# A change to a kernel

A Trainium2 kernel in raw Bass. Each change is traced through the code before it is run; then its result is given, and at the end why.

## The inputs

From the reference program:

~~~python
D_MODEL = 2048
BATCH = 1
SEQ = 256
DEPTH = 1
DEC_BATCH = 8
DEC_SEQ = 8
PAST_LEN = 2048
PAGE_SIZE = 128
D_MIX = 2 * D_MODEL
D_SSM = D_MIX // 2
D_CONV = D_MIX - D_SSM
SSD_HEAD_DIM = 64
SSD_HEADS = D_SSM // SSD_HEAD_DIM
SSD_GROUPS = 4
SSD_REP = SSD_HEADS // SSD_GROUPS
SSD_STATE = 128
SSD_CONV_W = 4
SSD_CHUNK = 128
D_XBC = D_SSM + 2 * SSD_GROUPS * SSD_STATE
CONF_CONV_W = 31
D_FF = 4 * D_MODEL
Z_END = D_SSM
XBC_END = Z_END + D_XBC
DT_END = XBC_END + SSD_HEADS
N_IN = DT_END + 2 * D_CONV
EPS = 1e-6
kernel_name = "hymba_ssd_conformer_sandwich_decoder_step"
_drawn_inputs = setup_inputs
def setup_inputs(seed: int = 0) -> dict:
    key = jax.random.key(seed)
    ks = jax.random.split(key, 24)
    nrm = lambda k, s, sc: jax.random.normal(k, s, jnp.float32) * sc
    dt0 = jnp.exp(jax.random.uniform(ks[8], (DEPTH, SSD_HEADS), jnp.float32) * (math.log(0.1) - math.log(0.001)) + math.log(0.001))
    dt_bias = dt0 + jnp.log(-jnp.expm1(-dt0))
    a_log = jnp.log(jax.random.uniform(ks[9], (DEPTH, SSD_HEADS), jnp.float32, 1.0, 16.0))
    return {
        "x_prompt": nrm(ks[0], (BATCH, SEQ, D_MODEL), 1.0),
        "x_sample": nrm(ks[1], (DEC_BATCH, DEC_SEQ, D_MODEL), 1.0),
        "state_ssm": nrm(ks[2], (DEPTH, DEC_BATCH, SSD_HEADS, SSD_HEAD_DIM, SSD_STATE), 0.3),
        "state_ssd_conv": nrm(ks[3], (DEPTH, DEC_BATCH, SSD_CONV_W - 1, D_XBC), 1.0),
        "state_conformer_conv": nrm(ks[4], (DEPTH, DEC_BATCH, CONF_CONV_W - 1, D_CONV), 0.5),
        "w_in": nrm(ks[5], (DEPTH, D_MODEL, N_IN), D_MODEL ** -0.5),
        "ssd_conv_w": nrm(ks[6], (DEPTH, SSD_CONV_W, D_XBC), SSD_CONV_W ** -0.5),
        "ssd_conv_b": nrm(ks[7], (DEPTH, D_XBC), 0.02),
        "dt_bias": dt_bias,
        "a_log": a_log,
        "d_skip": 1.0 + nrm(ks[10], (DEPTH, SSD_HEADS), 0.1),
        "ssd_norm_w": 1.0 + nrm(ks[11], (DEPTH, D_SSM), 0.05),
        "conf_conv_w": nrm(ks[12], (DEPTH, CONF_CONV_W, D_CONV), CONF_CONV_W ** -0.5),
        "conf_conv_b": nrm(ks[13], (DEPTH, D_CONV), 0.02),
        "conf_norm_w": 1.0 + nrm(ks[14], (DEPTH, D_CONV), 0.05),
        "conf_norm_b": nrm(ks[15], (DEPTH, D_CONV), 0.02),
        "w_out": nrm(ks[16], (DEPTH, D_MIX, D_MODEL), D_MIX ** -0.5),
        "norm_pre_mix": 1.0 + nrm(ks[17], (DEPTH, D_MODEL), 0.05),
        "norm_post_mix": 1.0 + nrm(ks[18], (DEPTH, D_MODEL), 0.05),
        "norm_pre_mlp": 1.0 + nrm(ks[19], (DEPTH, D_MODEL), 0.05),
        "norm_post_mlp": 1.0 + nrm(ks[20], (DEPTH, D_MODEL), 0.05),
        "w_up": nrm(ks[21], (DEPTH, D_MODEL, D_FF), D_MODEL ** -0.5),
        "w_down": nrm(ks[22], (DEPTH, D_FF, D_MODEL), D_FF ** -0.5),
    }
def setup_inputs(seed=0):
    import zlib
    import numpy as np
    out = dict(_drawn_inputs(seed))
    spreads = {}
    factors = {'conf_conv_b': 3.335, 'conf_norm_b': 6.93}
    for name, (base, spread) in spreads.items():
        noise = np.random.default_rng([zlib.crc32(name.encode()), seed]).standard_normal(out[name].shape)
        drawn = base * np.exp(spread * noise) if base else spread * noise
        out[name] = __import__('jax').numpy.asarray(drawn.astype(out[name].dtype))
    for name, factor in factors.items():
        out[name] = (out[name] * factor).astype(out[name].dtype)
    return out
~~~

## The kernel

This version passes the check below. Parts that the changes do not touch are left out, as marked.

~~~python
from contextlib import ExitStack
import numpy as np
import concourse.bass as bass
from concourse import mybir
F32 = mybir.dt.float32
F32R = mybir.dt.float32r
BF16 = mybir.dt.bfloat16
ALU = mybir.AluOpType
ACT = mybir.ActivationFunctionType
ds = bass.ds
P = 128
D = 2048
NT = D // P
SEQ = 256
NB, DS = 8, 8
TOK = SEQ + NB * DS
HEADS, HD, GROUPS, STATE = 32, 64, 4, 128
D_XBC = D + 2 * GROUPS * STATE
NX = D_XBC // P
TAPS, XTAPS = 31, 4
HALO, XHALO = TAPS - 1, XTAPS - 1
# ... lines 22 to 27 left out
VLEN = PEXT + NB * SEXT
# ... lines 29 to 33 left out
R_CONV, R_CB, R_NW, R_NB, R_SSD, R_PREMIX, R_POSTMIX, R_PREMLP, R_POSTMLP, R_XW, R_XB, R_DSKIP = (
    1, 32, 33, 34, 35, 36, 37, 38, 39, 40, 44, 0)
NROW = 45
Q_DT, Q_GLU, Q_XBC, Q_Z, Q_WC, Q_WS, Q_MLP = 0, 1, 17, 29, 37, 45, 53
# ... lines 38 to 42 left out
class Steps:
    def __init__(self, sem):
        self.sem, self.at, self.made = sem, 0, 0
    def inc(self, ins):
        ins.then_inc(self.sem, 1)
        self.at = self.at + 1
        self.made += 1
        return self.at
    def enter(self, i, first, per):
        self.top, self.per, self.first = self.at, per, first
        self.at = (i - first) * per + self.top
        self.made = 0
    def leave(self, turns):
        assert self.made == self.per, (self.made, self.per)
        self.at = self.top + turns * self.per
def build(nc, x_prompt, x_sample, state_ssm, state_ssd_conv, state_conf, w_in, ssd_conv_w, ssd_conv_b,
# ... lines 59 to 61 left out
    with ExitStack() as ctx:
        def sem(name):
            return ctx.enter_context(nc.semaphore(name))
        slab = ctx.enter_context(nc.sbuf_tensor("slab", [P, 53200], F32, align_bytes=64))
        base = (int(nc.sbuf_base) - 53200 * 4)
        cursor = [0]
        def place(name, shape, dt=F32, at=None):
            size = int(np.prod(shape[1:])) * (2 if dt == BF16 else 4)
            size = -(-size // 32) * 8
            off = cursor[0] if at is None else at
            if at is None:
                cursor[0] += size
            assert off + size <= 53200, (name, off, size)
            return nc.alloc_sbuf_tensor_at(name, shape, dt, offset=base + 4 * off)
# ... lines 76 to 78 left out
        raw = place("raw", [P, 4, 4, 256])
        whi = place("whi", [P, 4, 4, 256], F32R)
        wlo = place("wlo", [P, 4, 4, 256], F32R)
        ar = cursor[0]
        cursor[0] += 22240
        vx = place("vx", [P, NT, VLEN], at=ar)
        xb = place("xb", [P, NX, TOK], at=ar + NT * VLEN)
# ... lines 86 to 89 left out
        sst = place("sst", [NB * XHALO, D_XBC], at=ar + 15360)
# ... lines 91 to 109 left out
        par = place("par", [P, NT, NROW])
        sw = place("sw", [P, NX, XTAPS + 1])
        ident = place("ident", [P, P])
# ... lines 113 to 125 left out
        sm = cursor[0]
        xs = place("xs", [P, NX, NB * XHALO])
        xe = place("xe", [P, 2, 2, XLEN])
        vst = place("vst", [P, 2, VNEW])
# ... lines 130 to 136 stand in the diff
        t1 = place("t1", [P, 2, TOK], at=sm + 4320)
        ss = place("ss", [P, 4], at=sm + 4960)
        diag = place("diag", [P, 3, P], at=sm + 4968)
        dsk = place("dsk", [1, HEADS], at=sm)
        hw = place("hw", [HEADS, 8, TOK], at=ar + 18432)
        hst = place("hst", [96, TOK], at=ar + 18432 + 8 * TOK)
        hb = place("hb", [HEADS, 3, TOK], BF16, at=ar + 18432 + 9 * TOK)
        wgt = place("wgt", [P, 2, TOK], at=sm)
        h0 = place("h0", [P, 2, NB, P], at=sm + 640)
        hout = place("hout", [P, NB, P], at=sm + 2688)
        ecb = place("ecb", [P, 192], at=sm + 3712)
# ... lines 148 to 151 left out
        sq2 = place("sq2", [P, 2, TOK], at=sm)
        acc2 = place("acc2", [P, 2, TOK], at=sm + 640)
        rh = place("rh", [P, 2, TOK], at=sm + 1280)
        hs = place("hs", [P, 2, TOK], at=sm + 1920)
        t4 = place("t4", [P, 4, TOK], at=sm + 2560)
# ... lines 157 to 163 stand in the diff
        act_step, dve_step, pool_step = sem("act_step"), sem("dve_step"), sem("pool_step")
        x_in = [sem(f"x_in{c}") for c in range(3)]
        dsk_in = sem("dsk_in")
        par_in, cst_in, sst_in, dcol_in = sem("par_in"), sem("cst_in"), sem("sst_in"), sem("dcol_in")
        consts = sem("consts")
        x_trans, x_copied, t1_done = sem("x_trans"), sem("x_copied"), sem("t1_done")
        par_trans, par_done = sem("par_trans"), sem("par_done")
        rms_root, diag_done, rb_mm, rb_done = sem("rms_root"), sem("diag_done"), sem("rb_mm"), sem("rb_done")
        cst_trans, cst_done, sst_trans, sst_done = (
            sem("cst_trans"), sem("cst_done"), sem("sst_trans"), sem("sst_done"))
        xt_stored, halo_zero = sem("xt_stored"), sem("halo_zero")
# ... lines 175 to 181 stand in the diff
            sem("mean_mm"), sem("mean_done"), sem("cent_done"), sem("sq_ready"), sem("sq_used"),
            sem("var_root"), sem("cn_done"), sem("silu_done"))
        bt_ready, bt_trans, btok_ready, bm_ready, cb_done = (
            sem("bt_ready"), sem("bt_trans"), sem("btok_ready"), sem("bm_ready"), sem("cb_done"))
        xst_ready, xtile_trans, xd_ready, seg_done, exp_done, mixw_done = (
            sem("xst_ready"), sem("xtile_trans"), sem("xd_ready"), sem("seg_done"), sem("exp_done"),
            sem("mixw_done"))
        h0_in = [sem("h0_in0"), sem("h0_in1")]
        h0_trans, h0t_ready, pstart_done, hts_ready = (
            sem("h0_trans"), sem("h0t_ready"), sem("pstart_done"), sem("hts_ready"))
        selt_ready = sem("selt_ready")
        ecb_mm, ecb_ready, st_done, hnew_done, pst_done, y_done, y_read, g_done = (
            sem("ecb_mm"), sem("ecb_ready"), sem("st_done"), sem("hnew_done"), sem("pst_done"),
            sem("y_done"), sem("y_read"), sem("g_done"))
        hout_out, pst_out = sem("hout_out"), sem("pst_out")
        gss_done, gn_mm, gn_root, gn_done = sem("gss_done"), sem("gn_mm"), sem("gn_root"), sem("gn_done")
        xr_in, acc_done, rms_mm, root2, rb2_done, t4_done, x1_done = (
            sem("xr_in"), sem("acc_done"), sem("rms_mm"), sem("root2"), sem("rb2_done"), sem("t4_done"),
            sem("x1_done"))
        rh_done, hs_done, hhi_done, hid_ready = sem("rh_done"), sem("hs_done"), sem("hhi_done"), sem("hid_ready")
        ot_trans, ot_copied, y_out, old_rows = sem("ot_trans"), sem("ot_copied"), sem("y_out"), sem("old_rows")
# ... lines 203 to 211 left out
        def v_sample1(t, lo, hi):
            return vx[:, t, PEXT:VLEN].rearrange("p (b j) -> p b j", b=NB)[:, :, lo:hi]
        def seqs(ap):
            return ap.rearrange("p (b j) -> p b j", b=NB)
# ... lines 216 to 218 left out
        @block.sync
        def _(sp):
            for c in range(2):
# ... lines 222 to 231 stand in the diff
            def body(mat, pair0, cols, i):
                for p in range(2):
                    for kq in range(4):
                        load(mat[:, 4 * kq:4 * kq + 4, ds(cols[p] , 256)], pair0 + 2 * i + p, kq)
            with sp.Fori(0, 8) as i:
# ... lines 237 to 254 left out
        def _(pool):
            st = Steps(pool_step)
            pool.dma_start(prow[R_CONV:R_CONV + TAPS, :], conf_conv_w[0]).then_inc(par_in, 16)
# ... lines 258 to 261 left out
            pool.dma_start(prow[R_XW:R_XW + XTAPS, :], ssd_conv_w[0, :, 0:D]).then_inc(par_in, 16)
            pool.dma_start(prow[R_XB:R_XB + 1, :], ssd_conv_b[:, 0:D]).then_inc(par_in, 16)
            pool.dma_start(dsk[:], d_skip).then_inc(dsk_in, 16)
            pool.dma_start(prow2[0:XTAPS, :], ssd_conv_w[0, :, D:D_XBC]).then_inc(par_in, 16)
            pool.dma_start(prow2[XTAPS:XTAPS + 1, :], ssd_conv_b[:, D:D_XBC]).then_inc(par_in, 16)
# ... lines 267 to 303 left out
            pool.affine_select(out=blk[:], in_=blk[:], compare_op=ALU.is_ge, fill=0.0, base=64 + DS - 1,
                               pattern=[[DS, NB]], channel_multiplier=-1).then_inc(consts, 1)
# ... lines 306 to 308 left out
            pool.dma_start(sst[:], state_ssd_conv[0].rearrange("b j d -> (b j) d")).then_inc(sst_in, 16)
            pool.dma_start(dcol[:, 0:1], dt_bias.rearrange("o h -> h o")).then_inc(dcol_in, 16)
            pool.dma_start(dcol[:, 1:2], a_log.rearrange("o h -> h o")).then_inc(dcol_in, 16)
            pool.dma_start(s_cc[0, :, 0:HALO - DS, :], state_conf[0, :, DS:HALO, :]).then_inc(old_rows, 16)
# ... lines 313 to 316 left out
            pool.memset(vx[:, :, 0:HALO], 0.0).then_inc(halo_zero, 1)
            def plain():
                pool.sem_inc(pool_turn, 1)
            def gather_v(i):
                pool.wait_ge(read_dve, i + 1)
                if not (isinstance(i, int) and i == 0):
                    pool.wait_ge(vt_done, i)
                plain()
                pool.tensor_copy(vst[:, :, 0:HALO], v_prompt(2 * i, 2, SEQ, PEXT))
                for n in range(2):
                    last = pool.tensor_copy(seqs(vst[:, n, HALO:VNEW]), v_sample1(2 * i + n, HALO, SEXT))
                last.then_inc(vst_ready, 1)
            def store_v(i):
                pool.wait_ge(vtok_ready, i + 1)
                pool.dma_start(p_cc[0, 0, :, ds(256 * i, 256)], vtok[0:HALO, :]).then_inc(vout, 16)
                pool.dma_start(s_cc[0, :, HALO - DS:HALO, ds(256 * i, 256)], vtok[HALO:VNEW, :]
                               ).then_inc(vout, 16)
            def sum_tile(j):
                pool.wait_ge(conv_turn, j + 2)
                pool.wait_ge(pool_step, st.at)
                plain()
# ... lines 338 to 351 stand in the diff
                    pool.wait_ge(xwt_done, i)
                plain()
                pool.tensor_copy(xw[:, p, :, 0:XHALO], xe[:, p, :, XPEXT - XHALO:XPEXT])
                for n in range(2):
                    last = pool.tensor_copy(
                        seqs(xw[:, p, n, XHALO:XNEW]), seqs(xe[:, p, n, XPEXT:XLEN])[:, :, XSEXT - XHALO:XSEXT])
                last.then_inc(xw_ready, 1)
            def store_x(i):
                pool.wait_ge(xtok_ready, i + 1)
# ... lines 361 to 381 stand in the diff
                g = zg[:, 4 * i + j, :]
                if j == 0:
                    st.inc(pool.tensor_tensor(gss[:, i, :], g, g, ALU.mult))
                    return
                v = st.inc(pool.tensor_tensor(sqp[:], g, g, ALU.mult))
# ... lines 387 to 400 left out
            pool.sem_inc(gss_done, 1)
# ... lines 402 to 415 left out
            with pool.Fori(0, 8) as r:
                st.enter(r, 0, 2)
                pool.wait_ge(read_dve, 8 + r + 1)
                square_pair(2 * r)
                st.leave(8)
            pool.sem_inc(acc_done, 1)
# ... lines 422 to 428 left out
            pool.sem_inc(acc_done, 1)
# ... lines 430 to 433 left out
            for r in range(8):
                pool.wait_ge(read_dve, 32 + r + 1)
# ... lines 436 to 440 left out
            pool.sem_inc(acc_done, 1)
# ... lines 442 to 445 left out
        def _(act):
            st = Steps(act_step)
            def split(pair, kq, width=256):
                act.wait_ge(raw_ready[kq], 16 * (pair + 1))
                if not (isinstance(pair, int) and pair == 0):
                    act.wait_ge(weights_used, 4 * pair + kq - 3)
                act.activation(whi[:, kq, :, 0:width], raw[:, kq, :, 0:width], ACT.Copy).then_inc(hi_done, 1)
            def ahead(pair0, i, c):
                split(pair0 + 2 * i + (c + 2) // 4, (c + 2) % 4)
# ... lines 455 to 471 left out
            act.activation(sw[:, 0:NT, :], par[:, :, R_XW:R_XB + 1], ACT.Copy).then_inc(par_done, 1)
            act.wait_ge(rb_mm, 1)
            act.activation(rb[:], ps[:, 4, 0:TOK], ACT.Copy).then_inc(rb_done, 1)
# ... lines 475 to 477 left out
            for t in range(NT):
                act.wait_ge(x_trans, t + 1)
                act.activation(xt0[:, t, :], ps[:, t % 4, 0:TOK], ACT.Copy).then_inc(x_copied, 1)
# ... lines 481 to 485 left out
            split(Q_DT, 2, P)
            split(Q_DT, 3, P)
            split(Q_GLU, 0)
# ... lines 489 to 503 stand in the diff
                    act.wait_ge(dcol_in, 32)
                    act.activation(hw[:, 0, :], ps[0:HEADS, 4, 0:TOK], ACT.Identity, bias=dcol[:, 0:1]
# ... lines 506 to 518 left out
            def sigmoid(i):
                act.wait_ge(weights_used, 4 * (Q_GLU + 2 * i) + 4)
                if not (isinstance(i, int) and i == 0):
                    act.wait_ge(read_dve, i)
                act.activation(sg[:], gemm_bank(0), ACT.Sigmoid).then_inc(read_act, 1)
            def v_rows(i):
                act.wait_ge(vt_done, i + 1)
# ... lines 526 to 540 stand in the diff
                        v_rows(i - 1)
            glu(0)
            with act.Fori(1, 8) as i:
                glu(i)
            def xbc_evac(i, p):
                r = 2 * i + p
                act.wait_ge(weights_used, 4 * (Q_XBC + r) + 4)
                if not (isinstance(i, int) and i == 0):
                    act.wait_ge(xconv_done, r - 1)
                    act.wait_ge(xw_ready, r - 1)
                buf = xe[:, p, :, XPEXT:XLEN].rearrange("p n (b j) -> p n b j", b=NB)
# ... lines 552 to 557 stand in the diff
            def xbc_silu(i, p):
                act.wait_ge(xconv_done, 2 * i + p + 1)
                t = xb[:, ds(4 * i + 2 * p, 2), :]
                act.activation(t, t, ACT.Silu).then_inc(xb_done, 1)
            def x_rows(i):
                act.wait_ge(xwt_done, i + 1)
                if not (isinstance(i, int) and i == 0):
                    act.wait_ge(xout, 32 * i)
                act.activation(xtok[:], ps[0:XNEW, 5, :], ACT.Copy).then_inc(xtok_ready, 1)
            def xbc(i):
# ... lines 568 to 573 stand in the diff
                        xbc_evac(i, 0)
                    if c == 5:
                        xbc_silu(i, 0)
                        if first:
                            v_rows(7)
                        else:
# ... lines 580 to 586 stand in the diff
            def z_silu(i, p):
                act.wait_ge(weights_used, 4 * (Q_Z + 2 * i + p) + 4)
                act.activation(zg[:, ds(4 * i + 2 * p, 2), :], gemm_bank(p), ACT.Silu).then_inc(read_act, 1)
# ... lines 590 to 595 stand in the diff
                        x_rows(5)
                    if c == 3:
                        z_silu(i, 0)
                    if c == 7:
                        z_silu(i, 1)
# ... lines 601 to 611 left out
            for c in range(8):
                ahead(Q_Z, 3, c)
                if c == 1:
                    act.wait_ge(mean_mm, 1)
                    act.activation(rb[:], ps[:, 4, 0:TOK], ACT.Copy, scale=1.0 / D).then_inc(mean_done, 1)
# ... lines 617 to 623 left out
            act.activation(rb[:], ps[:, 4, 0:TOK], ACT.Sqrt, bias=eps[:, 0:1], scale=1.0 / D).then_inc(var_root, 1)
# ... lines 625 to 630 left out
            def conf_hi(t):
                act.wait_ge(silu_done, t + 1)
                if t == 0:
                    act.wait_ge(weights_used, 4 * Q_WC)
                act.activation(ahi[:, t, 0:SEQ], vx[:, t, 0:SEQ], ACT.Copy)
                act.activation(seqs(ahi[:, t, SEQ:TOK]), v_sample1(t, 0, DS), ACT.Copy).then_inc(ahi_done, 1)
# ... lines 637 to 641 left out
            def stage_x(T):
                if not (isinstance(T, int) and T == 0):
                    act.wait_ge(xtile_trans, T)
                act.activation(xst[:], xb[:, T, :], ACT.Copy).then_inc(xst_ready, 1)
            def stage_b(i):
                if not (isinstance(i, int) and i == 0):
                    act.wait_ge(cb_done, i)
                act.activation(bt[:], xb[:, NT + i, :], ACT.Copy).then_inc(bt_ready, 1)
# ... lines 650 to 659 left out
            def wc(i, final=False):
                for j in range(4):
                    T = 4 * i + j
                    first = isinstance(i, int) and i == 0 and j == 0
# ... lines 664 to 731 left out
            def up(q, i, start=False):
                for c in range(8):
# ... lines 734 to 738 left out
                    if c % 4 == 3:
# ... lines 740 to 744 left out
                        act.activation(hhi[:, ds(4 * i + 2 * p, 2), :], hs[:], ACT.Copy).then_inc(hhi_done, 1)
            def down(q, i, last=False):
                for c in range(8):
                    if not (last and c >= 6):
                        ahead(q_down(q), i, c)
                    if c % 4 == 3 and isinstance(q, int) and q == 0:
                        p = c // 4
                        act.wait_ge(weights_used, 4 * (q_down(q) + 2 * i + p) + 4)
# ... lines 753 to 770 left out
            act.activation(rb[:], ps[:, 4, 0:TOK], ACT.Sqrt, bias=eps[:, 0:1], scale=1.0 / D).then_inc(root2, 1)
# ... lines 772 to 787 left out
        @block.vector
        def _(dve):
            st = Steps(dve_step)
# ... lines 791 to 798 stand in the diff
            dve.wait_ge(consts, 3)
            v = st.inc(dve.reciprocal(ss[:, 0:3], ss[:, 0:3]))
            dve.wait_ge(dve_step, v)
            for c in range(3):
                last = dve.tensor_scalar(diag[:, c, :], ident[:], ss[:, c:c + 1], None, ALU.mult)
# ... lines 804 to 814 left out
            for t in range(NT):
# ... lines 816 to 818 left out
                dve.tensor_tensor(t1[:, t % 2, :], ps[:, t % 4, 0:TOK], rb[:], ALU.mult).then_inc(t1_done, 1)
# ... lines 820 to 826 left out
            def chain(ins):
                dve.wait_ge(dve_step, st.inc(ins))
# ... lines 829 to 831 left out
            def dt_part(c):
# ... lines 833 to 853 left out
                if c == 3:
# ... lines 855 to 866 left out
                    dve.tensor_tensor(seqs(hw[:, DL, SEQ:TOK]),
                                      seqs(hw[:, E, SEQ:TOK])[:, :, DS - 1:DS].to_broadcast([HEADS, NB, DS]),
                                      seqs(hw[:, E, SEQ:TOK]), ALU.subtract).then_inc(dt_dve, 1)
# ... lines 870 to 876 left out
                if c in (5, 6):
                    r, dst = ((E, cum3), (ECUM, ecum3))[c - 5]
# ... lines 879 to 888 left out
            def make_v(i):
                dve.wait_ge(weights_used, 4 * (Q_GLU + 2 * i + 1) + 4)
                dve.wait_ge(read_act, i + 1)
                dve.tensor_tensor(v_prompt(2 * i, 2, HALO, PEXT), ps[:, 2:4, 0:SEQ], sg[:, :, 0:SEQ], ALU.mult)
                for n in range(2):
                    last = dve.tensor_tensor(v_sample1(2 * i + n, HALO, SEXT), seqs(ps[:, 2 + n, SEQ:TOK]),
# ... lines 895 to 926 stand in the diff
                            dve.wait_ge(halo_zero, 1)
                            dve.wait_ge(cst_done, NT)
                    else:
                        conv(i - 1, c)
                    if c == 7:
                        make_v(i)
            glu(0)
            with dve.Fori(1, 8) as i:
                st.enter(i, 1, CONV_STEPS)
                glu(i)
                st.leave(7)
# ... lines 938 to 965 stand in the diff
                    if c == 7:
                        xconv(i, 1)
            xbc(0)
            with dve.Fori(1, 6) as i:
                st.enter(i, 1, CONV_STEPS + 2 * XCONV_STEPS)
                xbc(i)
# ... lines 972 to 978 stand in the diff
                st.enter(i, 1, CONV_STEPS)
                z(i)
                st.leave(2)
            def on_group(gg, op, sem_, chained):
                m = rb[:, 0:SEQ].unsqueeze(1).to_broadcast([P, 4, SEQ])
                dve.tensor_tensor(v_prompt(4 * gg, 4, 0, SEQ), v_prompt(4 * gg, 4, 0, SEQ), m, op)
                for n in range(4):
                    v = v_sample1(4 * gg + n, 0, DS)
# ... lines 987 to 993 stand in the diff
                    dve.wait_ge(msum_done, 1)
                    for gg in range(4):
                        on_group(gg, ALU.subtract, cent_done, False)
            dve.wait_ge(var_root, 1)
            v = st.inc(dve.reciprocal(rb[:], rb[:]))
            dve.wait_ge(dve_step, v)
# ... lines 1000 to 1002 left out
            for t in range(NT):
                dve.wait_ge(ahi_done, NT + t + 1)
                dve.tensor_tensor(alo[:, t, 0:SEQ], vx[:, t, 0:SEQ], ahi[:, t, 0:SEQ].bitcast(F32), ALU.subtract)
                dve.tensor_tensor(seqs(alo[:, t, SEQ:TOK]), v_sample1(t, 0, DS),
                                  seqs(ahi[:, t, SEQ:TOK].bitcast(F32)), ALU.subtract).then_inc(act_ready, 1)
            xt3 = ps[:, 4, 0:384].rearrange("p (c h d) -> p c h d", c=3, h=2)
            def wc(i):
                for j in range(4):
                    T = 4 * i + j
                    first = isinstance(i, int) and i == 0 and j == 0
# ... lines 1013 to 1048 left out
                    dve.wait_ge(dve_step, v)
                    dve.tensor_tensor(pst[:], ps[:, 4, P:2 * P], s0s[:], ALU.add).then_inc(pst_done, 1)
# ... lines 1051 to 1055 left out
                    dve.wait_ge(dve_step, v2)
# ... lines 1057 to 1115 left out
            def up(q, i, start=False):
                for c in range(8):
# ... lines 1118 to 1122 left out
                    if c % 4 == 3:
                        p = c // 4
                        n = 8 * q + 2 * i + p
                        dve.wait_ge(weights_used, 4 * (q_up(q) + 2 * i + p) + 4)
# ... lines 1127 to 1132 left out
            def down(q, i, last=False):
                for c in range(8):
                    if not (last and c >= 6):
                        ahead(q_down(q), i, c)
                    if c % 4 == 3 and not (isinstance(q, int) and q == 0):
                        p = c // 4
                        dve.wait_ge(weights_used, 4 * (q_down(q) + 2 * i + p) + 4)
                        m = ya[:, ds(4 * i + 2 * p, 2), :]
                        dve.tensor_tensor(m, gemm_bank(p), m, ALU.add).then_inc(read_dve, 1)
# ... lines 1142 to 1147 left out
            with dve.Fori(1, 3) as q:
# ... lines 1149 to 1152 left out
                dve.wait_ge(read_dve, 8 * q + 16)
# ... lines 1154 to 1160 left out
            dve.wait_ge(dve_step, v)
            dve.wait_ge(read_dve, 40)
            for g in range(4):
# ... lines 1164 to 1167 left out
                for n in range(4):
                    t = 4 * g + n
                    dve.scalar_tensor_tensor(out=mix[:, t, :], in0=t4[:, n, :],
                                             scalar=par[:, t, R_POSTMLP:R_POSTMLP + 1], in1=mix[:, t, :],
                                             op0=ALU.mult, op1=ALU.add).then_inc(x1_done, 1)
# ... lines 1173 to 1179 stand in the diff
                        kk = 4 * kq + k
                        wh, wl = whi[:, kq, k, n * P:(n + 1) * P], wlo[:, kq, k, n * P:(n + 1) * P]
                        pe.matmul(out, wh, hi[:, kk, :], start=(kk == 0), stop=False)
                        pe.matmul(out, wh, lo[:, kk, :], start=False, stop=False)
                        last = pe.matmul(out, wl, hi[:, kk, :], start=False, stop=(kk == NT - 1))
                last.then_inc(weights_used, 1)
# ... lines 1186 to 1208 left out
            pe.matmul(ps[:, 4, P:SEQ], ones[:], diag[:, 1, :], start=True, stop=True)
            pe.matmul(ps[:, 4, SEQ:TOK], ones[:], diag[:, 2, 0:64], start=True, stop=True).then_inc(rb_mm, 1)
            for t in range(4, NT):
                turn_x(t)
# ... lines 1213 to 1231 stand in the diff
                pe.wait_ge(act_ready, 4 * kq + 4)
                granule(Q_DT, kq, 4, ahi, alo, tiles=1)
            def turn_dt():
                pe.wait_ge(dt_dve, 3)
                for c, off in enumerate((0, P, TOK - P)):
                    last = pe.transpose(ps[:, 4, c * 96:(c + 1) * 96], hst[:, off:off + P], ident[0:96, 0:96])
                last.then_inc(dt_trans, 1)
# ... lines 1239 to 1245 stand in the diff
                    last = pe.transpose(ps[0:VNEW, 5, n * P:(n + 1) * P], vst[:, n, :], ident[:])
                last.then_inc(vt_done, 1)
            def glu(i):
                first = isinstance(i, int) and i == 0
                for p in range(2):
                    if first:
                        pe.wait_ge(x_copied, NT)
                    elif p == 0:
                        pe.wait_ge(read_act, i)
                    else:
                        pe.wait_ge(read_dve, i)
# ... lines 1257 to 1266 stand in the diff
                            turn_v(i - 1)
            glu(0)
            with pe.Fori(1, 8) as i:
                glu(i)
# ... lines 1271 to 1281 left out
            def xbc(i):
                first = isinstance(i, int) and i == 0
                for p in range(2):
                    if first:
                        pe.wait_ge(*((read_act, 8) if p == 0 else (read_dve, 8)))
                    else:
                        pe.wait_ge(read_act, 8 + 2 * i + p - 1)
                    for kq in range(4):
                        granule(Q_XBC + 2 * i + p, kq, 2 * p, ahi, alo)
                        if p == 1 and kq == 0:
                            turn_v(7) if first else turn_xw(i - 1)
# ... lines 1293 to 1295 left out
            def z(i, tail=False):
                for p in range(2):
                    pe.wait_ge(read_act, 20 + 2 * i + p - 1)
                    for kq in range(4):
                        granule(Q_Z + 2 * i + p, kq, 2 * p, ahi, alo)
                        if isinstance(i, int) and i == 0 and p == 1 and kq == 0:
                            turn_xw(5)
                        if tail and p == 0 and kq == 0:
                            pe.wait_ge(msum_done, 1)
                            pe.wait_ge(dt_ready, 1)
                            pe.matmul(ps[:, 4, 0:TOK], ones[:], msum[:], start=True, stop=True
                                      ).then_inc(mean_mm, 1)
                        if tail and p == 1:
                            pe.wait_ge(sq_ready, kq + 1)
                            if kq == 0:
                                pe.wait_ge(mean_done, 1)
                            for n in range(4):
                                last = pe.matmul(ps[:, 4, 0:TOK], ones[:], sqb[:, n, :],
                                                 start=(kq == 0 and n == 0), stop=(kq == 3 and n == 3))
                            last.then_inc(sq_used, 1)
# ... lines 1316 to 1319 left out
            def scan_front(i, j):
                T = 4 * i + j
                first = isinstance(i, int) and i == 0 and j == 0
# ... lines 1323 to 1375 left out
            def scan_back(i, j):
                T = 4 * i + j
                first = isinstance(i, int) and i == 0 and j == 0
# ... lines 1379 to 1402 left out
            def wc(i):
                first = isinstance(i, int) and i == 0
# ... lines 1405 to 1508 left out
~~~

## The check

Each version is built for the chip and then run in the instruction-level simulator with its race detector on. The run must end, and the outputs must be finite and agree with the reference within bounds. A version can fail by a data race, a semaphore race, a deadlock, NaN or inf, wrong values, a read of memory that it has not written, or a refusal by the build. The simulator fills memory that was never written with NaN and refuses most reads of bytes that still belong to an earlier tile. The race detector takes semaphore waits and drains, with what follows from them, as order. Queue order serves between TensorE's matmuls and transposes, except in the row-tile case below; on another engine it does not order a compute instruction's write after an earlier compute instruction's read, whatever the distance. It also counts as data races, when nothing orders them, two engines on one PSUM bank and 32-partition quadrant, reads included; two matmuls from different row tiles of one tiling mode into one bank and quadrant; and two Pool instructions in which different Q7 cores both read or both write the same 16 partitions, the cores being counted from each operand's start partition. A wait on an engine's compute instruction covers its earlier compute instructions. Most reads of SBUF or PSUM bytes last written under another tensor's name are refused, padding included.

## Change 1, to the kernel above

~~~diff
--- before.py
+++ after.py
@@ -130,7 +130,7 @@
         vtok = place("vtok", [VNEW, 256])
         xw = place("xw", [P, 2, 2, XNEW])
         xtok = place("xtok", [XNEW, 512])
-        vacc = place("vacc", [P, TOK])
+        vacc = place("vacc", [P, 2, TOK])
         sg = place("sg", [P, 2, TOK])
         msum = place("msum", [P, TOK])
         sqb = place("sqb", [P, 4, TOK])
@@ -157,7 +157,8 @@
         rb2 = place("rb2", [P, TOK], at=sm + 3840)
         ps = ctx.enter_context(nc.psum_tensor("ps", [P, 8, 512], F32))
         raw_ready = [sem(f"raw_ready{s}") for s in range(4)]
-        hi_done, lo_done, weights_used = sem("hi_done"), sem("lo_done"), sem("weights_used")
+        hi_done, weights_used = sem("hi_done"), sem("weights_used")
+        lo_done = [sem(f"lo_done{s}") for s in range(4)]
         ahi_done, act_ready = sem("ahi_done"), sem("act_ready")
         read_act, read_dve = sem("read_act"), sem("read_dve")
         pool_turn = sem("pool_turn")
@@ -175,7 +176,7 @@
         dt_act, dt_dve, dt_trans, dt_ready = sem("dt_act"), sem("dt_dve"), sem("dt_trans"), sem("dt_ready")
         vst_ready, vt_done, vtok_ready, vout = (
             sem("vst_ready"), sem("vt_done"), sem("vtok_ready"), sem("vout"))
-        conv_turn, msum_done = sem("conv_turn"), sem("msum_done")
+        conv_turn, conv_begun, msum_done = sem("conv_turn"), sem("conv_begun"), sem("msum_done")
         xconv_done, xb_done, xw_ready, xwt_done, xtok_ready, xout = (
             sem("xconv_done"), sem("xb_done"), sem("xw_ready"), sem("xwt_done"), sem("xtok_ready"), sem("xout"))
         mean_mm, mean_done, cent_done, sq_ready, sq_used, var_root, cn_done, silu_done = (
@@ -222,10 +223,8 @@
                 sp.dma_start(xn[:, c, :], x_prompt[0, c * P:(c + 1) * P, :]).then_inc(x_in[c], 16)
             sp.dma_start(xn[0:NB * DS, 2, :], x_sample.rearrange("b s d -> (b s) d")).then_inc(x_in[2], 16)
             def load(src, pair, kq, width=256):
-                if isinstance(pair, int) and pair == 0:
-                    pass
-                else:
-                    sp.wait_ge(lo_done, 4 * pair + kq - 3)
+                if not (isinstance(pair, int) and pair == 0):
+                    sp.wait_ge(lo_done[kq], pair)
                 sp.dma_start(raw[:, kq, :, 0:width], src).then_inc(raw_ready[kq], 16)
             for kq in range(4):
                 load(in_k[:, 4 * kq:4 * kq + 4, COL_DT:COL_DT + P], Q_DT, kq, P)
@@ -338,14 +337,27 @@
                 pool.tensor_tensor(msum[:, 0:SEQ], msum[:, 0:SEQ], vx[:, j, 0:SEQ], ALU.add)
                 st.inc(pool.tensor_tensor(seqs(msum[:, SEQ:TOK]), seqs(msum[:, SEQ:TOK]),
                                           v_sample1(j, 0, DS), ALU.add))
-            gather_v(0)
+            def split(pair0, i, c):
+                pair, kq = pair0 + 2 * i + (c + 2) // 4, (c + 2) % 4
+                pool.wait_ge(hi_done, 4 * pair + kq + 1)
+                pool.tensor_tensor(wlo[:, kq, :, :], raw[:, kq, :, :], whi[:, kq, :, :].bitcast(F32),
+                                   ALU.subtract).then_inc(lo_done[kq], 1)
+            def glu(i):
+                first = isinstance(i, int) and i == 0
+                split(Q_GLU, i, 1)
+                split(Q_GLU, i, 3)
+                split(Q_GLU, i, 5)
+                if not first:
+                    store_v(i - 1)
+                split(Q_GLU, i, 7)
+                gather_v(i)
+                if not first:
+                    sum_tile(i - 1)
+            glu(0)
             with pool.Fori(1, 8) as i:
                 st.enter(i, 1, 1)
-                store_v(i - 1)
-                sum_tile(i - 1)
-                gather_v(i)
+                glu(i)
                 st.leave(7)
-            store_v(7)
             def gather_x(i, p):
                 pool.wait_ge(read_act, 8 + 2 * i + p + 1)
                 if p == 0 and not (isinstance(i, int) and i == 0):
@@ -361,21 +373,39 @@
                 pool.dma_start(p_sc[0, 0, :, ds(512 * i, 512)], xtok[0:XHALO, :]).then_inc(xout, 16)
                 pool.dma_start(s_sc[0].rearrange("b j d -> (b j) d")[:, ds(512 * i, 512)], xtok[XHALO:XNEW, :]
                                ).then_inc(xout, 16)
-            gather_x(0, 0)
-            gather_x(0, 1)
-            sum_tile(7)
+            def xbc(i):
+                split(Q_XBC, i, 1)
+                split(Q_XBC, i, 3)
+                gather_x(i, 0)
+                split(Q_XBC, i, 5)
+                if isinstance(i, int) and i == 0:
+                    store_v(7)
+                else:
+                    store_x(i - 1)
+                split(Q_XBC, i, 7)
+                gather_x(i, 1)
+                sum_tile(7 + i)
+            xbc(0)
             with pool.Fori(1, 6) as i:
                 st.enter(i, 1, 1)
-                gather_x(i, 0)
-                store_x(i - 1)
-                gather_x(i, 1)
-                sum_tile(7 + i)
+                xbc(i)
                 st.leave(5)
-            store_x(5)
-            for j in range(13, 16):
-                sum_tile(j)
+            def z(i):
+                for c in (1, 3, 5):
+                    split(Q_Z, i, c)
+                if isinstance(i, int) and i == 0:
+                    store_x(5)
+                split(Q_Z, i, 7)
+                sum_tile(13 + i)
+            z(0)
+            with pool.Fori(1, 3) as i:
+                st.enter(i, 1, 1)
+                z(i)
+                st.leave(2)
             pool.wait_ge(pool_step, st.at)
             pool.sem_inc(msum_done, 1)
+            for c in (1, 3, 5, 7):
+                split(Q_Z, 3, c)
             def square_tile(i, j):
                 pool.wait_ge(g_done, 4 * i + j + 1)
                 plain()
@@ -489,15 +519,14 @@
             split(Q_GLU, 1)
             def conv_states(batch):
                 act.wait_ge(xt_stored, 16)
-                for t in range(4 * batch, 4 * batch + 4):
+                for t in range(2 * batch, 2 * batch + 2):
                     act.wait_ge(cst_trans, t + 1)
                     act.activation(v_sample1(t, 0, HALO), ps[:, 6 + t % 2, 0:NB * HALO].rearrange(
                         "p (b j) -> p b j", b=NB), ACT.Copy).then_inc(cst_done, 1)
-            def xconv_states():
-                act.wait_ge(sst_trans, 1)
-                act.activation(xs[:, 0:12, :], ps[:, 7, 0:288].rearrange("p (t r) -> p t r", t=12), ACT.Copy)
-                act.activation(xs[:, 12:24, :], ps[:, 5, 0:288].rearrange("p (t r) -> p t r", t=12), ACT.Copy
-                               ).then_inc(sst_done, 1)
+            def xconv_states(h):
+                act.wait_ge(sst_trans, h + 1)
+                act.activation(xs[:, 12 * h:12 * h + 12, :], ps[:, 5, 0:288].rearrange("p (t r) -> p t r", t=12),
+                               ACT.Copy).then_inc(sst_done, 1)
             def dt_part(c):
                 if c == 0:
                     act.wait_ge(weights_used, 4)
@@ -526,15 +555,25 @@
                 if not (isinstance(i, int) and i == 0):
                     act.wait_ge(vout, 32 * i)
                 act.activation(vtok[:], ps[0:VNEW, 5, 0:256], ACT.Copy).then_inc(vtok_ready, 1)
+            def conv_begin(j):
+                act.wait_ge(conv_turn, j + 1)
+                for e, k in ((0, TAPS - 1), (1, TAPS - 2)):
+                    w = par[:, j, R_CONV + k:R_CONV + k + 1]
+                    func, b = (ACT.Copy, 0.0) if e else (ACT.Identity, par[:, j, R_CB:R_CB + 1])
+                    act.activation(vacc[:, e, 0:SEQ], vx[:, j, k:k + SEQ], func, scale=w, bias=b)
+                    last = act.activation(seqs(vacc[:, e, SEQ:TOK]), v_sample1(j, k, k + DS), func, scale=w,
+                                          bias=b)
+                last.then_inc(conv_begun, 1)
             def glu(i):
                 for c in range(8):
                     ahead(Q_GLU, i, c)
+                    if c == 0 and not (isinstance(i, int) and i == 0):
+                        conv_begin(i - 1)
                     if isinstance(i, int) and i == 0:
                         dt_part(c)
-                        if 1 <= c <= 4:
-                            conv_states(c - 1)
-                        if c == 5:
-                            xconv_states()
+                        conv_states(c)
+                        if c in (2, 4):
+                            xconv_states(c // 2 - 1)
                     if c == 3:
                         sigmoid(i)
                     if c == 5 and not (isinstance(i, int) and i == 0):
@@ -552,6 +591,10 @@
                 act.activation(buf[:, :, :, 0:XHALO],
                                xs[:, ds(4 * i + 2 * p, 2), :].rearrange("p n (b j) -> p n b j", b=NB), ACT.Copy)
                 act.activation(xe[:, p, :, XHALO:XPEXT], ps[:, 2 * p:2 * p + 2, 0:SEQ], ACT.Copy)
+                for n in range(2):
+                    t = 4 * i + 2 * p + n
+                    act.activation(xb[:, t, :], ps[:, 2 * p + n, 0:TOK], ACT.Identity,
+                                   scale=sw[:, t, XTAPS - 1:XTAPS], bias=sw[:, t, XTAPS:XTAPS + 1])
                 act.activation(buf[:, :, :, XHALO:XSEXT],
                                ps[:, 2 * p:2 * p + 2, SEQ:TOK].rearrange("p n (b j) -> p n b j", b=NB),
                                ACT.Copy).then_inc(read_act, 1)
@@ -568,6 +611,8 @@
                 first = isinstance(i, int) and i == 0
                 for c in range(8):
                     ahead(Q_XBC, i, c)
+                    if c == 0:
+                        conv_begin(7 + i)
                     if c == 1 and not first:
                         xbc_silu(i - 1, 1)
                     if c == 3:
@@ -580,7 +625,7 @@
                             x_rows(i - 1)
                     if c == 7:
                         xbc_evac(i, 1)
-            act.wait_ge(sst_done, 1)
+            act.wait_ge(sst_done, 2)
             xbc(0)
             with act.Fori(1, 6) as i:
                 xbc(i)
@@ -590,6 +635,8 @@
             def z(i):
                 for c in range(8):
                     ahead(Q_Z, i, c)
+                    if c == 0:
+                        conv_begin(13 + i)
                     if isinstance(i, int) and i == 0 and c == 1:
                         xbc_silu(5, 1)
                     if isinstance(i, int) and i == 0 and c == 5:
@@ -791,8 +838,10 @@
             def split(pair, kq, width=256):
                 dve.wait_ge(hi_done, 4 * pair + kq + 1)
                 dve.tensor_tensor(wlo[:, kq, :, 0:width], raw[:, kq, :, 0:width],
-                                  whi[:, kq, :, 0:width].bitcast(F32), ALU.subtract).then_inc(lo_done, 1)
-            def ahead(pair0, i, c):
+                                  whi[:, kq, :, 0:width].bitcast(F32), ALU.subtract).then_inc(lo_done[kq], 1)
+            def ahead(pair0, i, c, shared=False):
+                if shared and c % 2:
+                    return
                 split(pair0 + 2 * i + (c + 2) // 4, (c + 2) % 4)
             dve.memset(vacc[:], 0.0).then_inc(conv_turn, 1)
             dve.wait_ge(rms_root, 1)
@@ -895,32 +944,33 @@
                                              seqs(sg[:, n, SEQ:TOK]), ALU.mult)
                 last.then_inc(read_dve, 1)
                 dve.wait_ge(read_dve, i + 1)
-            CUTS = [31, 27, 23, 19, 15, 11, 7, 3, 0]
-            tap_at = [0, 0]
+            CUTS = [29, 29, 25, 21, 17, 13, 9, 4, 0]
+            part_at = [0] * 4
             def conv(j, c):
-                acc = (vacc[:, 0:SEQ], seqs(vacc[:, SEQ:TOK]))
                 if c == 0:
-                    dve.wait_ge(conv_turn, j + 1)
+                    return
+                if c == 1:
+                    dve.wait_ge(conv_begun, j + 1)
                 for k in range(CUTS[c] - 1, CUTS[c + 1] - 1, -1):
-                    w = par[:, j, R_CONV + k:R_CONV + k + 1]
+                    e = k % 2
+                    acc = (vacc[:, e, 0:SEQ], seqs(vacc[:, e, SEQ:TOK]))
                     src = (vx[:, j, k:k + SEQ], v_sample1(j, k, k + DS))
-                    out = acc if k else src
                     for s in range(2):
-                        if k == TAPS - 1:
-                            ins = dve.tensor_scalar(acc[s], src[s], w, par[:, j, R_CB:R_CB + 1],
-                                                    ALU.mult, ALU.add)
-                        else:
-                            dve.wait_ge(dve_step, tap_at[s])
-                            ins = dve.scalar_tensor_tensor(out=out[s], in0=src[s], scalar=w, in1=acc[s],
-                                                           op0=ALU.mult, op1=ALU.add)
-                        if k == 0 and s == 1:
-                            ins.then_inc(conv_turn, 1)
-                        else:
-                            tap_at[s] = st.inc(ins)
-            CONV_STEPS = 2 * TAPS - 1
+                        if k < TAPS - 4:
+                            dve.wait_ge(dve_step, part_at[2 * e + s])
+                        part_at[2 * e + s] = st.inc(dve.scalar_tensor_tensor(
+                            out=acc[s], in0=src[s], scalar=par[:, j, R_CONV + k:R_CONV + k + 1], in1=acc[s],
+                            op0=ALU.mult, op1=ALU.add))
+                if c == 7:
+                    dve.wait_ge(dve_step, part_at[0])
+                    st.inc(dve.tensor_tensor(vx[:, j, 0:SEQ], vacc[:, 0, 0:SEQ], vacc[:, 1, 0:SEQ], ALU.add))
+                    dve.wait_ge(dve_step, part_at[1])
+                    dve.tensor_tensor(v_sample1(j, 0, DS), seqs(vacc[:, 0, SEQ:TOK]), seqs(vacc[:, 1, SEQ:TOK]),
+                                      ALU.add).then_inc(conv_turn, 1)
+            CONV_STEPS = 2 * (TAPS - 2) + 1
             def glu(i):
                 for c in range(8):
-                    ahead(Q_GLU, i, c)
+                    ahead(Q_GLU, i, c, shared=True)
                     if isinstance(i, int) and i == 0:
                         dt_part(c)
                         if c == 7:
@@ -938,28 +988,25 @@
             def xconv(i, p):
                 dve.wait_ge(read_act, 8 + 2 * i + p + 1)
                 last_at = [0] * 4
-                for k in range(XTAPS - 1, -1, -1):
+                for k in range(XTAPS - 2, -1, -1):
                     for n in range(2):
                         t = 4 * i + 2 * p + n
                         src = (xe[:, p, n, k:k + SEQ], seqs(xe[:, p, n, XPEXT:XLEN])[:, :, k:k + DS])
                         dst = (xb[:, t, 0:SEQ], seqs(xb[:, t, SEQ:TOK]))
                         w = sw[:, t, k:k + 1]
                         for s in range(2):
-                            if k == XTAPS - 1:
-                                ins = dve.tensor_scalar(dst[s], src[s], w, sw[:, t, XTAPS:XTAPS + 1],
-                                                        ALU.mult, ALU.add)
-                            else:
+                            if k < XTAPS - 2:
                                 dve.wait_ge(dve_step, last_at[2 * n + s])
-                                ins = dve.scalar_tensor_tensor(out=dst[s], in0=src[s], scalar=w, in1=dst[s],
-                                                               op0=ALU.mult, op1=ALU.add)
+                            ins = dve.scalar_tensor_tensor(out=dst[s], in0=src[s], scalar=w, in1=dst[s],
+                                                           op0=ALU.mult, op1=ALU.add)
                             if k == 0 and n == 1 and s == 1:
                                 ins.then_inc(xconv_done, 1)
                             else:
                                 last_at[2 * n + s] = st.inc(ins)
-            XCONV_STEPS = 4 * XTAPS - 1
+            XCONV_STEPS = 4 * (XTAPS - 1) - 1
             def xbc(i):
                 for c in range(8):
-                    ahead(Q_XBC, i, c)
+                    ahead(Q_XBC, i, c, shared=True)
                     conv(7 + i, c)
                     if c == 3:
                         xconv(i, 0)
@@ -972,7 +1019,7 @@
                 st.leave(5)
             def z(i):
                 for c in range(8):
-                    ahead(Q_Z, i, c)
+                    ahead(Q_Z, i, c, shared=True)
                     conv(13 + i, c)
             z(0)
             with dve.Fori(1, 3) as i:
@@ -987,7 +1034,7 @@
                     last = dve.tensor_tensor(v, v, seqs(rb[:, SEQ:TOK]), op)
                 last.then_inc(sem_, 1)
             for c in range(8):
-                ahead(Q_Z, 3, c)
+                ahead(Q_Z, 3, c, shared=True)
                 if c == 1:
                     dve.wait_ge(mean_done, 1)
                     dve.wait_ge(conv_turn, NT + 1)
@@ -1173,7 +1220,7 @@
         @block.tensor
         def _(pe):
             def granule(pair, kq, bank, hi, lo, tiles=2):
-                pe.wait_ge(lo_done, 4 * pair + kq + 1)
+                pe.wait_ge(lo_done[kq], pair + 1)
                 for n in range(tiles):
                     out = ps[:, bank + n, 0:TOK]
                     for k in range(4):
@@ -1213,19 +1260,20 @@
             def turn_conv_states(batch):
                 pe.wait_ge(par_done, 1)
                 pe.wait_ge(cst_in, 32)
-                for t in range(4 * batch, 4 * batch + 4):
+                for t in range(2 * batch, 2 * batch + 2):
                     if t >= 2:
                         pe.wait_ge(cst_done, t - 1)
                     for h in range(2):
                         last = pe.transpose(ps[:, 6 + t % 2, h * 120:h * 120 + 120], cst[:, h, t * P:(t + 1) * P],
                                             ident[0:120, 0:120])
                     last.then_inc(cst_trans, 1)
-            def turn_xconv_states():
+            def turn_xconv_states(h):
                 pe.wait_ge(sst_in, 16)
-                pe.wait_ge(cst_done, NT)
-                for t in range(NX):
-                    last = pe.transpose(ps[:, 7 if t < 12 else 5, (t % 12) * 24:(t % 12) * 24 + 24],
-                                        sst[:, t * P:(t + 1) * P], ident[0:24, 0:24])
+                if h:
+                    pe.wait_ge(sst_done, h)
+                for t in range(12):
+                    last = pe.transpose(ps[:, 5, t * 24:t * 24 + 24], sst[:, (12 * h + t) * P:(12 * h + t + 1) * P],
+                                        ident[0:24, 0:24])
                 last.then_inc(sst_trans, 1)
             pe.wait_ge(rb_done, 1)
             for kq in range(4):
@@ -1239,7 +1287,7 @@
             def turn_v(i):
                 pe.wait_ge(vst_ready, i + 1)
                 if isinstance(i, int) and i == 0:
-                    pe.wait_ge(sst_done, 1)
+                    pe.wait_ge(sst_done, 2)
                 else:
                     pe.wait_ge(vtok_ready, i)
                 for n in range(2):
@@ -1257,10 +1305,10 @@
                     for kq in range(4):
                         granule(Q_GLU + 2 * i + p, kq, 2 * p, ahi, alo)
                         c = 4 * p + kq
-                        if first and 1 <= c <= 4:
-                            turn_conv_states(c - 1)
-                        if first and c == 5:
-                            turn_xconv_states()
+                        if first:
+                            turn_conv_states(c)
+                        if first and c in (2, 4):
+                            turn_xconv_states(c // 2 - 1)
                         if first and c == 6:
                             turn_dt()
                         if not first and p == 1 and kq == 0:
~~~

### Trace

1. Hunks in order.
- `vacc` grows to `[P, 2, TOK]`.
- `lo_done` becomes four semaphores, and `conv_begun` is new.
- SP `load` waits `lo_done[kq]`.
- Pool takes the odd-`c` splits and interleaves them with gathers, stores and sums.
- ACT: `conv_states` handles two tiles per call, `xconv_states(h)` uses bank 5 twice, and `conv_begin` writes both halves of `vacc`. `xbc_evac` writes the first x tap into `xb`.
- DVE: `ahead` skips odd `c` when shared. `conv` runs 29 taps in two partials plus an add, and `xconv` runs three taps.
- PE: waits `lo_done[kq]`; the state transposes are rearranged.

2. Which engine increments each `lo_done[kq]`? `(c + 2) % 4` gives kq 2, 0, 2, 0 for c = 0, 2, 4, 6 and kq 3, 1, 3, 1 for c = 1, 3, 5, 7. In the shared stretch DVE has kq 0 and 2, and Pool has 1 and 3. Could the first Pool increment overtake a DVE one on `lo_done[3]`? Pool's first is pair 1, kq 3, waiting `hi_done >= 8`. ACT's split for it waits `weights_used >= 4*1+3-3 = 4`, which is granule (0, 3). PE ran that after `pe.wait_ge(lo_done[kq], pair + 1)`, so lo_done[3] was already 1. The handover is ordered.

3. `raw` and `wlo` reuse. SP overwrites slot kq for a pair after `lo_done[kq] >= pair`, when the split of pair-1 has read it; that split had waited for ACT's read through `hi_done`. Pool writes `wlo` after `hi_done`, which follows `weights_used >= 4*pair+kq-3`, so PE has finished with the previous contents. Both close.

4. Can Pool's order deadlock? In glu(1), Pool does splits 1, 3, 5, then `store_v(0)` waits `vtok_ready >= 1`. ACT supplies it at c = 5 from `vt_done >= 1`. PE's `turn_v(0)` follows granule c = 4 and needs `vst_ready >= 1` from `gather_v(0)` in the previous turn. Split 7 feeds only the next turn. `gather_v(1)` waits `read_dve >= 2`, from `make_v(1)` at DVE's c = 7, which waits for earlier granules and ACT's `sigmoid(1)`. No cycle appears here. The xbc turn follows the same pattern: `store_x(i - 1)` waits on `x_rows(i - 1)`, whose transposes come at p = 1, kq = 0.

5. Conv step count: `CUTS` yields k = 28..25 at c = 1, down to 3..0 at c = 7. That is 29 taps by two parts, 58, plus one counted add: 59 = `2 * (TAPS - 2) + 1`. k = 28 and 27 are the first on e = 0 and 1, and k < 27 waits on its own partial, two taps back. The final add overwrites `vx[:, j, 0:SEQ]`. Waiting `part_at[0]` (k = 0, s = 0) covers all earlier prompt reads, k = 1 among them. `part_at[1]` covers the sample part. This is ordered.

6. xconv step count: 3 taps x 2 tiles x 2 parts = 12, one of which goes to `xconv_done`, leaving 11 = `4 * 3 - 1`. The first DVE tap waits `read_act`, attached to ACT's last evacuation write, and so covers ACT's `xb` writes. `xb` spans 9440..17120 words from `ar` if VLEN is 590, overlapping `sst` at 15360; ACT waits `sst_done >= 2`, after the transposes that read `sst`. That closes.

7. State transposes. Half 0 fills bank 5 at c = 2. Half 1 waits `sst_done >= 1`, and `turn_v(0)` waits 2. Banks 6 and 7 alternate with `cst_done >= t - 1`. ACT and PE take matching c values, and these waits, with ACT's on `cst_trans` and `sst_trans`, order them.

8. `conv_begin(j)` is a new ACT reader of `vx` and a writer of `vacc`. Its only wait is `act.wait_ge(conv_turn, j + 1)`. Middle trip, j = 4 (glu(5)): conv_turn 5 means conv(3) has finished, in DVE's glu(4), well after `make_v(2)` wrote tiles 4 and 5. `vacc` is free too, since the add of conv(3) carries that increment. At the last, j = 15, tile 15 comes from `make_v(7)` and conv_turn 16 follows it. These hold.

9. First trip, j = 0, at ACT's glu(1), c = 0. The wait is `conv_turn >= 1`, which is met by `dve.memset(vacc[:], 0.0).then_inc(conv_turn, 1)` near the start of the DVE stream. That orders `vacc` but says nothing of `vx`. ACT reads `vx[:, 0, 30:286]` and `vx[:, 0, 29:285]`, whose columns from 30 are written by `make_v(0)` through `v_prompt(0, 2, HALO, PEXT)`, the last act of DVE's glu(0).

10. Does another wait order ACT after `make_v(0)`? Just before, `ahead(Q_GLU, 1, 0)` splits pair 3, kq 2. It waits `weights_used >= 4*3+2-3 = 11` and `raw_ready[2] >= 64`. `make_v(0)` itself waits `weights_used >= 12`, so count 11 cannot imply it. The raw load waited `lo_done[2] >= 3`, the DVE split of pair 2, kq 2, at c = 4 of glu(0), before `make_v`. PE's granule for count 11 depends on that same split. PE's `turn_dt` depends on `dt_dve`, issued before `make_v(0)`.

11. Could `read_dve` close it? The ACT wait `act.wait_ge(read_dve, i)` stands in `sigmoid(1)` at c = 3, after `conv_begin(0)` at c = 0. Part of ACT's `dt_part` is left out, but DVE's `dt_part` instructions all precede `make_v(0)`, so a wait on them would not cover it. Pool's `gather_v(0)` waits `read_dve >= 1`, yet its result reaches ACT only after c = 0. `halo_zero` has no printed ACT wait either, though for column 29 count 11 follows Pool's split of pair 1, kq 3, issued after that memset.

12. Effect: perhaps ACT reads first and takes whatever stood in those bytes. Semaphores do not order the DVE write of tile 0 and the ACT read, whatever the timing. A read of unwritten or foreign bytes may be what surfaces; the earlier overlay on these columns is in omitted lines.

13. Remaining: ACT's `Identity` and `Copy` with `[P, 1]` scale are legal operands. The `vacc` growth is 1280 bytes per partition; the total cannot be formed from the printed lines.

14. Ranking: the unordered pair `make_v(0)` write and `conv_begin(0)` read of `vx` tile 0 holds on every schedule, so a data race is forecast. A refused or NaN read of the same bytes is the alternative face.

Verdict before the run: it fails with a data race (chance of passing: 5 in 100).

### Result

The version failed with a data race.

~~~text
RaceCondition: Single-core race (core 0)
WRITE(t1_105) without proper synchronization with prior op WRITE(msum_103) which is Pool instruction #53, but this WRITE is only synchronized with Pool instructions through #45.
Prior Instruction I-677 :  PL Memset out=[dt.float32@msum_103_set:[[320, 128], [1, 320]]] mode=Const constant=0 
Current Instruction I-3481 : DVE TensorTensor wait:S[x_copied]>=1 out=[dt.float32@t1_105_set:[[640, 128], [1, 320]]] in=[dt.float32@ps_set:[[4096, 128], [1, 320]], dt.float32@rb_91_set:[[320, 128], [1, 320]]] op=AluOpType.mult  update:S[t1_done]++1
~~~

## Trying a fix

The message pairs Pool's `Memset` of `msum` (instruction 53) with DVE's `t1` write; DVE is ordered only through Pool's 45. The two should share no bytes. From `sm`, the placements before `vacc` take 576+1392+192+256+112+512 = 3040 words. Formerly `msum` ended and `sqb` began at 4320, where `t1` lay. The growth of `vacc` by 320 words puts `msum` at 4320..4640, while `at=sm + 4320` stayed. A repair has to restore the overlay on `sqb` alone, now 4640..5920. Moving `t1`, `ss` and `diag` by 320 does so; a wait would not, since the sums need the zeros of `msum`. Steps 9 to 12 hold a second fault: `conv_begin(0)` reads `vx` without a wait for `make_v(0)`. ACT needs `read_dve` at `i` before it.

~~~diff
--- before.py
+++ after.py
@@ -135,7 +135,7 @@
         msum = place("msum", [P, TOK])
         sqb = place("sqb", [P, 4, TOK])
-        t1 = place("t1", [P, 2, TOK], at=sm + 4320)
-        ss = place("ss", [P, 4], at=sm + 4960)
-        diag = place("diag", [P, 3, P], at=sm + 4968)
+        t1 = place("t1", [P, 2, TOK], at=sm + 4640)
+        ss = place("ss", [P, 4], at=sm + 5280)
+        diag = place("diag", [P, 3, P], at=sm + 5288)
         dsk = place("dsk", [1, HEADS], at=sm)
         hw = place("hw", [HEADS, 8, TOK], at=ar + 18432)
@@ -569,4 +569,5 @@
                     ahead(Q_GLU, i, c)
                     if c == 0 and not (isinstance(i, int) and i == 0):
+                        act.wait_ge(read_dve, i)
                         conv_begin(i - 1)
                     if isinstance(i, int) and i == 0:
~~~

`t1` takes 4640..5280, `ss` starts at 5280 and `diag` ends at 5672, all inside `sqb`. The new wait orders ACT after `make_v(0)`, which follows `halo_zero` and `cst_done`. No cycle arises, because `make_v(i - 1)` needs only granules and a sigmoid of the previous turn. The risk left is in overlays and early waits on unprinted lines, such as the state transposes now begun at c = 0, so passing is likelier than not. Chance of passing: 66 in 100.

The patched version passed the check.

The run confirms the two hunks together. Neither was tested alone, so the second fault stays a reading of the code; no chip ran the version. The patch cures the overlap and gives up no part of the change.

The 3040 words rest on XLEN, VNEW and XNEW, inferred from their uses. "A repair has to restore the overlay on `sqb` alone" is too strict. A DVE wait for the memset would still let `t1` overwrite the zeros, but a Pool wait for the last use of `t1`, placed before the memset, would order these bytes too (not run). "needs only granules and a sigmoid" is too narrow: `make_v(i - 1)` also follows `conv(i - 2, 7)`, still without a cycle.

## Why change 1 failed

The check takes only semaphore waits and drains, with what follows from them, as order between engines; two writes to the same bytes without it race, whatever the tensors are called. Before the change the layout kept the two buffers apart.

For the second fault the same rule holds between a DVE write and an ACT read: `conv_turn` at 1 counts only the memset of `vacc`.

A chip can be harmed by the overlap (not run). The engines are unsynchronized: if a `t1` write follows the memset, products of the transposed input and `rb` stay in the accumulator and enter what `sum_tile` adds up, and if the memset falls between a `t1` write and its read, it zeroes those products. A memset after the last use of `t1` does no harm.

The trace in hindsight. The forecast of a data race was right but by another cause: steps 9 to 12 decided it on `vx`, while the message names `msum` and `t1`. Step 1 noted that `vacc` grows and step 13 counted 1280 bytes, yet neither carried the shift to `at=sm + 4320`.

The `vx` pair is a second fault by the printed code. The failing run stopped before it could show, and no run isolates it. The patched version orders it with `act.wait_ge(read_dve, i)` before `conv_begin(i - 1)`. Step 11 had found that wait too late, at c = 3.

Step 11 leaned on left-out ACT lines, and step 12 guessed the timing. The results settle neither.

To carry over. When a buffer placed by a running cursor grows, recompute the range of each later buffer and compare it with every overlay at a fixed offset, with the lifetimes of both users.
